# A change to a kernel

A Trainium2 kernel in raw Bass. Each change is traced through the code before it is run; then its result is given, and at the end why.

## The inputs

From the reference program:

~~~python
D_MODEL = 1024
BATCH = 1
SEQ = 512
DEPTH = 2
CONV_CH = D_MODEL // 2
CONV_WIDTH = 31
SGU_CH = D_MODEL // 2
SGU_GROUPS = 8
SGU_GROUP_CH = SGU_CH // SGU_GROUPS
SGU_CHUNK = 128
EVEN_IN = 2 * CONV_CH + 2 * SGU_CH
ATTN_GROUPS = ((128, 1), (512, 4), (2048, 16))
N_ATTN_GROUPS = len(ATTN_GROUPS)
HEADS_PER_GROUP = 8
HEAD_DIM = 128
ATTN_WIDTH = HEADS_PER_GROUP * HEAD_DIM
ODD_IN = N_ATTN_GROUPS * 3 * ATTN_WIDTH
ATTN_BLOCK = 128
ROT_DIM = HEAD_DIM // 4
ROPE_THETA = 500000.0
FFN_HIDDEN = ((-(-8 * D_MODEL // 3) + 255) // 256) * 256
N_EVEN = (DEPTH + 1) // 2
N_ODD = DEPTH // 2
DN_ALPHA = (2.0 * DEPTH) ** 0.25
DN_BETA = (8.0 * DEPTH) ** -0.25
LN_EPS = 1e-5
kernel_name = 'hybrid_conv_sgu_dilated_attn_deepnorm'
_drawn_inputs = setup_inputs
def setup_inputs(seed: int = 0) -> dict:
    key = jax.random.key(seed)
    ks = jax.random.split(key, 20)
    f32 = jnp.float32
    def nrm(k, shape, scale):
        return jax.random.normal(k, shape, f32) * scale
    x = jax.random.normal(ks[0], (BATCH, SEQ, D_MODEL), f32)
    positions = jnp.broadcast_to(jnp.arange(SEQ, dtype=jnp.int32), (BATCH, SEQ))
    ev_w_in = nrm(ks[1], (N_EVEN, D_MODEL, EVEN_IN), D_MODEL ** -0.5)
    ev_conv_w = nrm(ks[2], (N_EVEN, CONV_WIDTH, CONV_CH), CONV_WIDTH ** -0.5)
    ev_conv_b = nrm(ks[3], (N_EVEN, CONV_CH), 0.02)
    ev_conv_ln_g = 1.0 + nrm(ks[4], (N_EVEN, CONV_CH), 0.05)
    ev_conv_ln_b = nrm(ks[5], (N_EVEN, CONV_CH), 0.02)
    ev_sgu_ln_g = 1.0 + nrm(ks[6], (N_EVEN, SGU_CH), 0.05)
    ev_sgu_ln_b = nrm(ks[7], (N_EVEN, SGU_CH), 0.02)
    ev_w_spatial = nrm(ks[8], (N_EVEN, SGU_GROUPS, SGU_CHUNK, SGU_CHUNK), SGU_CHUNK ** -0.5)
    ev_b_spatial = 1.0 + nrm(ks[9], (N_EVEN, SGU_GROUPS, SGU_CHUNK), 0.1)
    ev_w_out = nrm(ks[10], (N_EVEN, CONV_CH + SGU_CH, D_MODEL), DN_BETA * (CONV_CH + SGU_CH) ** -0.5)
    od_w_qkv = nrm(ks[11], (N_ODD, D_MODEL, ODD_IN), D_MODEL ** -0.5)
    od_w_out = nrm(ks[12], (N_ODD, ATTN_WIDTH, D_MODEL), DN_BETA * ATTN_WIDTH ** -0.5)
    ffn_w_gate = nrm(ks[13], (DEPTH, D_MODEL, FFN_HIDDEN), D_MODEL ** -0.5)
    ffn_w_up = nrm(ks[14], (DEPTH, D_MODEL, FFN_HIDDEN), D_MODEL ** -0.5)
    ffn_w_down = nrm(ks[15], (DEPTH, FFN_HIDDEN, D_MODEL), DN_BETA * FFN_HIDDEN ** -0.5)
    ln_g = 1.0 + nrm(ks[16], (DEPTH, 2, D_MODEL), 0.05)
    ln_b = nrm(ks[17], (DEPTH, 2, D_MODEL), 0.02)
    return {'x': x, 'positions': positions,
            'ev_w_in': ev_w_in, 'ev_conv_w': ev_conv_w, 'ev_conv_b': ev_conv_b,
            'ev_conv_ln_g': ev_conv_ln_g, 'ev_conv_ln_b': ev_conv_ln_b,
            'ev_sgu_ln_g': ev_sgu_ln_g, 'ev_sgu_ln_b': ev_sgu_ln_b,
            'ev_w_spatial': ev_w_spatial, 'ev_b_spatial': ev_b_spatial, 'ev_w_out': ev_w_out,
            'od_w_qkv': od_w_qkv, 'od_w_out': od_w_out,
            'ffn_w_gate': ffn_w_gate, 'ffn_w_up': ffn_w_up, 'ffn_w_down': ffn_w_down,
            'ln_g': ln_g, 'ln_b': ln_b}
def setup_inputs(seed=0):
    import zlib
    import numpy as np
    out = dict(_drawn_inputs(seed))
    spreads = {}
    factors = {'ev_conv_b': 8.0,
     'ev_conv_ln_g': 6.241,
     'ev_conv_ln_b': 25.919,
     'ev_sgu_ln_g': 8.0,
     'ev_sgu_ln_b': 43.976,
     'ev_b_spatial': 3.469}
    for name, (base, spread) in spreads.items():
        noise = np.random.default_rng([zlib.crc32(name.encode()), seed]).standard_normal(out[name].shape)
        drawn = base * np.exp(spread * noise) if base else spread * noise
        out[name] = __import__('jax').numpy.asarray(drawn.astype(out[name].dtype))
    for name, factor in factors.items():
        out[name] = (out[name] * factor).astype(out[name].dtype)
    return out
~~~

## The kernel

This version passes the check below. Parts that the changes do not touch are left out, as marked.

~~~python
from contextlib import ExitStack
import numpy as np
import concourse.bass as bass
from concourse import mybir
F32 = mybir.dt.float32
F32R = mybir.dt.float32r
I32 = mybir.dt.int32
ACT = mybir.ActivationFunctionType
ALU = mybir.AluOpType
AXX = mybir.AxisListType.X
P = 128
D_MODEL = 1024
SEQ = 512
TILES = SEQ // P
# ... lines 15 to 23 left out
ROT = DH // 4
ROPE_THETA = 500000.0
NG = 3
DIL = 4
FFN = 2816
KF = FFN // P
# ... lines 30 to 32 left out
MASKED = -3.0e38
SHIFT_TILES = TILES - 1
SCALED_PARTS = 5
SLAB = 1024
RING = 4
N_IN, N_OUT, N_UP, N_DOWN, N_ATT = 16, 8, 2 * KF, KF, 72
# ... lines 39 to 41 left out
S_DOWN0 = S_UP0 + N_UP
S_ATT = S_DOWN0 + N_DOWN
# ... lines 44 to 50 stand in the diff
V_SLABS = NG * 4
TURN_SLABS = QK_SLABS + V_SLABS
BLOCKS_A = 2 * TILES - 1
BLOCKS = BLOCKS_A + 2 * TILES
PLAIN_TILES = 2
UNITS = KF - PLAIN_TILES
HALF = SEQ // 2
WARM_PRODUCTS = 10
KH = KD // 2
HT_FIRST = 3
HT_RING = 9
# ... lines 62 to 64 left out
MT = P // DIL
# ... lines 66 to 78 left out
    own = np.where(row >= col, 0.0, MASKED)
# ... lines 80 to 86 left out
    half = ROT // 2
# ... lines 88 to 91 left out
def trunk(nc, x, positions, ev_w_in, ev_conv_w, ev_conv_b, ev_conv_ln_g, ev_conv_ln_b, ev_sgu_ln_g,
# ... lines 93 to 95 left out
    with ctx:
        def sb(name, shape, dt=F32, scope=ctx):
            return scope.enter_context(nc.sbuf_tensor(name, shape, dt))
        def sem(name):
            return ctx.enter_context(nc.semaphore(name))
# ... lines 101 to 104 left out
        w_stage = [stage[:, j, :] for j in range(RING)]
        w_hi = [sb(f"w_hi{j}", [P, SLAB], F32R) for j in range(RING)]
        w_lo = [sb(f"w_lo{j}", [P, SLAB], F32R) for j in range(RING)]
# ... lines 108 to 123 left out
        pq = ctx.enter_context(nc.psum_tensor("pq", [P, 8, 512], F32))
# ... lines 125 to 140 left out
        with ExitStack() as s:
            ht = sb("ht", [P, KF, SEQ], F32, s)
            hr_hi = sb("hr_hi", [P, HT_FIRST, SEQ], F32R, s)
            hr_lo = sb("hr_lo", [P, HT_FIRST, SEQ], F32R, s)
            xs_hi = sb("xs_hi", [P, 3, KH, HALF], F32R, s)
            xs_lo = sb("xs_lo", [P, 3, KH, HALF], F32R, s)
            sums = sb("sums", [P, 3, SEQ], F32, s)
            gate = sb("gate", [P, 2, SEQ], F32, s)
# ... lines 149 to 152 left out
            def ht_rows(k):
                slot = k % HT_RING
                if slot < HT_FIRST:
                    return hr_hi[:, slot, :], hr_lo[:, slot, :]
# ... lines 157 to 162 stand in the diff
            pos_i = ones[:, :].bitcast(I32)
        with ExitStack() as s:
# ... lines 165 to 180 left out
            m_den = sb("m_den", [P, QUAD, TILES], F32, s)
# ... lines 182 to 187 stand in the diff
        w_loaded = [sem(f"w_loaded{j}") for j in range(RING)]
        w_hi_ready = sem("w_hi_ready")
        w_lo_ready = sem("w_lo_ready")
        w_used = sem("w_used")
# ... lines 192 to 234 left out
        acc_done = sem("acc_done")
# ... lines 236 to 261 left out
        s12_lo_set = sem("s12_lo_set")
        s3_lo_set = sem("s3_lo_set")
        d_lo_set = sem("d_lo_set")
        a1_used = sem("a1_used")
        s12_used = sem("s12_used")
        s3_used = sem("s3_used")
        p3_done = sem("p3_done")
        d_used = sem("d_used")
# ... lines 270 to 277 left out
        gate_set = sem("gate_set")
# ... lines 279 to 284 stand in the diff
        near_done = sem("near_done")
# ... lines 286 to 321 left out
        def plain(slab):
            return slab - sum(min(max(slab - up - RING, 0), N_UP - RING) for up in (S_UP0, S_UP1))
# ... lines 324 to 369 left out
        def head_rows(head):
            t_hi, t_lo = (ot_hi, ot_lo) if head < QUAD else (xt_hi, xt_lo)
# ... lines 372 to 374 left out
        class Link:
            def __init__(self, eng, which):
                self.eng, self.sem, self.n = eng, which, 0
            def mark(self, ins):
                ins.then_inc(self.sem, 1)
                self.n = self.n + 1
# ... lines 381 to 386 stand in the diff
            def cols(w, c):
# ... lines 388 to 390 left out
            def rows(w, k):
                return chunks(w)[:, k:k + 1, :]
# ... lines 393 to 404 left out
            if S_ATT <= slab < S_OUT1:
                turn, n = divmod(slab - S_ATT, TURN_SLABS)
                if n < QK_SLABS:
                    return cols(od_w_qkv[0], (n // 2 % NG * 3 + n % 2) * HEADS + turn * QUAD + n // (2 * NG))
                g, a = divmod(n - QK_SLABS, 4)
                return square(od_w_qkv[0], 2 * a, (g * 3 + 2) * HEADS * DH + turn * QUAD * DH)
            if S_DOWN0 <= slab < S_ATT:
# ... lines 412 to 419 stand in the diff
            def load_view(slab, turns, view):
                slot = slab % RING
                behind_units = [(up // S_UP1, slab - up - N_UP) for up in (S_UP0, S_UP1)
                                if up + N_UP <= slab < up + N_UP + RING]
                if behind_units:
                    layer, j = behind_units[0]
# ... lines 426 to 432 stand in the diff
            def load_ln(e, layer, which):
                if e:
                    sp.wait_ge(x_normed, 2 * SHIFT_TILES * e)
                    sp.wait_ge(x_normed_end, 2 * e)
                if e == 2:
                    sp.wait_ge(qk_set, HEADS * NG)
# ... lines 439 to 441 left out
            sp.dma_start(ident[:, :], ident_in).then_inc(ident_loaded, 16)
            for i in range(TILES):
                sp.dma_start(x_res[:, i, :], x[0, i * P:(i + 1) * P, :]).then_inc(x_loaded[i], 16)
# ... lines 445 to 465 left out
            def load_up(first, layer):
# ... lines 467 to 471 left out
                with sp.Fori(2, N_UP // RING) as t:
                    for j in range(RING):
                        slot = (first + j) % RING
# ... lines 475 to 498 stand in the diff
            for half in range(2):
                cols = slice(half * 512, (half + 1) * 512)
                sp.wait_ge(x_normed_end, 2 * 3 + half + 1)
                sp.dma_start(out[0, SHIFT_TILES * P:SEQ, cols], x_res[:, SHIFT_TILES, cols]).then_inc(out_stored, 16)
            sp.wait_ge(out_stored, 16 * (TILES + 1))
        @block.gpsimd
        def _(pool):
# ... lines 506 to 508 left out
            def split_low(slab, turns=0):
                pool.wait_ge(w_hi_ready, plain(slab) + 1 + RING * turns)
                pool.tensor_tensor(w_lo[slab % RING][:, :], w_stage[slab % RING][:, :],
                                   w_hi[slab % RING][:, :].bitcast(F32), ALU.subtract).then_inc(w_lo_ready, 1)
# ... lines 513 to 517 left out
            def norm(e, following):
                if e < 3:
                    split_low(following)
                add_shift(e, 0)
                add_shift(e, 1)
                if e < 3:
                    split_low(following + 1)
                add_shift(e, 2)
                if e < 3:
                    split_low(following + 2)
                    if e in (0, 2):
                        keep_x(e, following)
                    else:
                        split_low(following + 3)
# ... lines 532 to 559 left out
            def feed_forward(down, e):
                with pool.Fori(0, N_DOWN // RING) as t:
                    for j in range(RING):
                        split_low(down + j, t)
# ... lines 564 to 577 stand in the diff
                pe.wait_ge(w_lo_ready, plain(slab) + 1 + RING * turns)
            def columns(slab, bank, tiles=(0, TILES)):
                hi, lo = (w[slab % RING][:, :].rearrange("p (k n) -> p k n", n=P) for w in (w_hi, w_lo))
# ... lines 581 to 591 left out
            def columns_behind_norm(first, banks, e):
                pe.wait_ge(xt_set, 2 * TILES * (e + 1) + 4)
                for j, bank in enumerate(banks):
                    slab_ready(first + j)
                    columns(first + j, bank, (0, 2))
                    if j == 1:
                        turn_x(e + 1, 2)
                        turn_x(e + 1, 3)
# ... lines 600 to 611 stand in the diff
                    if e and i < SHIFT_TILES:
                        pe.wait_ge(x_normed, 2 * ((e - 1) * SHIFT_TILES + i) + half + 1)
                    elif e:
# ... lines 615 to 746 left out
            def finish_tiles(e, slab, rows):
                for j in range(3):
                    slab_ready(slab + j)
                for i in range(TILES):
                    for j, (t_hi, t_lo) in enumerate(rows):
                        last = both_halves(slab + j, t_hi, t_lo, i, False, j == 2)
                        if i == TILES - 1:
                            last.then_inc(w_used, 1)
                            if j < 2 and e < 3:
                                turn_x(e + 1, j)
                    if i < TILES - 1:
                        last.then_inc(acc_done, 1)
            for k in range(CC):
                pe.wait_ge(mixlo_set, CC + k + 1)
# ... lines 761 to 766 stand in the diff
                b11 = [t[:, 0:KH, lo_half] for t in (xt_hi, xt_lo)]
# ... lines 768 to 771 left out
                def block_product(bank, slot, half, x_block, first):
                    if slot is None:
                        hi, lo = (half_chunks(t[:, 0, 2 * half:2 * half + 2, :].rearrange("p k n -> p (k n)"))
                                  for t in (xs_hi, xs_lo))
                    else:
                        hi, lo = (half_chunks(w[(up + slot) % RING][:, half * 512:(half + 1) * 512]) for w in (w_hi, w_lo))
                    o = bank[:, lo_half]
                    for k in range(KH):
                        pe.matmul(o, hi[:, k, :], x_block[0][:, k, :], start=(first and k == 0), stop=False,
                                  skip_group_check=True)
# ... lines 782 to 830 left out
                columns(up + 3, 5).then_inc(w_used, 1)
# ... lines 832 to 843 left out
                difference(last, last % 2)
# ... lines 845 to 850 stand in the diff
                        pe.wait_ge(hid_set, done + KF - 1)
                        whole_rows(down, *ht_rows(0), first=True, banks_read=(hid_set, done + KF))
                    else:
                        whole_rows(down + k, *ht_rows(k))
                pe.wait_ge(ht_set, done + KF)
# ... lines 856 to 998 left out
        def _(act):
            def split_high(slab, turns=0):
                act.wait_ge(w_loaded[slab % RING], 16 * (slab // RING + 1) + 16 * turns)
                behind_units = [(up // S_UP1, slab - up - N_UP) for up in (S_UP0, S_UP1)
                                if up + N_UP <= slab < up + N_UP + RING]
                if behind_units:
                    layer, j = behind_units[0]
# ... lines 1006 to 1018 stand in the diff
                    if e == 1:
                        squares, values_in = ht[:, 2 * i:2 * i + 2, :], tile_banks(i)
# ... lines 1021 to 1043 left out
                def split(j):
                    if e < 3:
                        split_high(following + j)
# ... lines 1047 to 1060 stand in the diff
                root(2)
                split(1)
# ... lines 1063 to 1157 left out
            def feed_forward(layer, up, down, e):
# ... lines 1159 to 1204 left out
                def keep_q2(u, par):
                    act.wait_ge(q2_done, base + u + 1)
                    act.wait_ge(hid_set, done + u + 1)
                    act.activation(gate[:, par, 0:HALF], unit_banks(par)[1][:, 0:HALF], ACT.Copy).then_inc(q2_kept_set, 1)
                def keep_z(u, par, static=None):
# ... lines 1210 to 1212 left out
                    act.activation(z_kept[:, :], unit_banks(par)[2][:, 0:HALF], ACT.Copy).then_inc(z_kept_set, 1)
                def unit_gate(u, par):
                    act.wait_ge(c12_set, base + u + 1)
                    act.activation(gate[:, par, :], gate[:, par, :], ACT.Silu).then_inc(gate_set, 1)
                def high_ht(k):
                    act.wait_ge(hid_set, done + k + 1)
                    if k >= HT_RING:
                        act.wait_ge(w_used, plain(down + k - HT_RING) + 1)
# ... lines 1221 to 1226 stand in the diff
                    keep_q2(u + 1, 1 - par)
                    if static is None or static < UNITS - 2:
# ... lines 1229 to 1231 left out
                    if static == UNITS - 2:
# ... lines 1233 to 1239 stand in the diff
                high_a1(0, 0, 0)
                high_x(2, xs_hi[:, 1, :, :], x_v, -1.0)
# ... lines 1242 to 1246 left out
                act.wait_ge(w_used, plain(up) + RING)
# ... lines 1248 to 1253 left out
                with act.Fori(0, (UNITS - 4) // 2) as t:
                    for j in range(2):
                        unit_step(2 * t + 1 + j, 1 - j)
# ... lines 1257 to 1262 stand in the diff
                high_ht(2)
                unit_gate(last, last % 2)
                split_high(down + 3)
# ... lines 1266 to 1396 left out
        def _(dve):
            link = Link(dve, dve_link)
            def x_low(e, i):
                for half in range(2):
                    n = 2 * TILES * e + 2 * i + half + 1
                    dve.wait_ge(xt_hi_set, n)
# ... lines 1403 to 1410 stand in the diff
                summed = halves(x_res[:, i, :]) if final_tile(e, i) else banks
                link.mark(dve.scalar_tensor_tensor(out=summed, in0=halves(x_res[:, i, :]), scalar=ALPHA, in1=banks,
                                                   op0=ALU.mult, op1=ALU.subtract if e % 2 else ALU.add,
# ... lines 1414 to 1417 left out
            def norm_gain(e, i):
# ... lines 1419 to 1429 left out
                dve.scalar_tensor_tensor(out=banks, in0=banks, scalar=neg_mean[:, i:i + 1], in1=halves(norm_g[:, :]),
                                         op0=ALU.add, op1=ALU.mult).then_inc(x_gained, 1)
# ... lines 1432 to 1434 left out
            def norm_end(e, i):
# ... lines 1436 to 1439 left out
                for half in range(2):
# ... lines 1441 to 1456 stand in the diff
                norm_gain(e, 2)
                norm_scale(e, 2)
                norm_in(e, 3)
                norm_gain(e, 3)
                norm_end(e, 3)
                low(2)
                low(3)
# ... lines 1464 to 1621 left out
            def feed_forward(layer, up, e):
# ... lines 1623 to 1700 left out
                def corner_22(u, par):
# ... lines 1702 to 1704 left out
                    dve.tensor_tensor(bank_u[:, HALF:SEQ], bank_u[:, 0:HALF], z_kept[:, :], ALU.add).then_inc(c22_set, 1)
                def corner_12(u, par):
                    dve.wait_ge(p3_done, base + u + 1)
                    dve.tensor_tensor(gate[:, par, HALF:SEQ], u_kept[:, par, :], unit_banks(par)[2][:, 0:HALF], ALU.add
                                      ).then_inc(c12_set, 1)
                def unit_hidden(u, par):
                    dve.wait_ge(gate_set, done + PLAIN_TILES + u + 1)
                    dve.wait_ge(c22_set, base + u + 1)
                    dve.wait_ge(d_used, base + u + 1)
                    dve.tensor_tensor(ht[:, bass.ds(u + PLAIN_TILES, 1), :].rearrange("p a n -> p (a n)"),
                                      unit_banks(par)[0], gate[:, par, :], ALU.mult).then_inc(hid_set, 1)
                def low_ht(k):
# ... lines 1717 to 1722 stand in the diff
                    low_s12(u + 1)
# ... lines 1724 to 1729 left out
                    if more:
                        sum31(u + 2, par, None if static is None else static + 2)
# ... lines 1732 to 1738 stand in the diff
                    unit_hidden(u, par)
# ... lines 1740 to 1757 left out
                with dve.Fori(0, (UNITS - 4) // 2) as t:
                    for j in range(2):
                        unit_step(2 * t + 1 + j, 1 - j)
# ... lines 1761 to 1766 stand in the diff
                for k in range(2, KF):
                    low_ht(k)
                    if layer == 0 and k in (8, 9, 10, 11):
# ... lines 1770 to 1925 left out
~~~

## The check

Each version is built for the chip and then run in the instruction-level simulator with its race detector on. The run must end, and the outputs must be finite and agree with the reference within bounds. A version can fail by a data race, a semaphore race, a deadlock, NaN or inf, wrong values, a read of memory that it has not written, or a refusal by the build. The simulator fills memory that was never written with NaN and refuses most reads of bytes that still belong to an earlier tile. The race detector takes semaphore waits and drains, with what follows from them, as order. Queue order serves between TensorE's matmuls and transposes, except in the row-tile case below; on another engine it does not order a compute instruction's write after an earlier compute instruction's read, whatever the distance. It also counts as data races, when nothing orders them, two engines on one PSUM bank and 32-partition quadrant, reads included; two matmuls from different row tiles of one tiling mode into one bank and quadrant; and two Pool instructions in which different Q7 cores both read or both write the same 16 partitions, the cores being counted from each operand's start partition. A wait on an engine's compute instruction covers its earlier compute instructions. Most reads of SBUF or PSUM bytes last written under another tensor's name are refused, padding included.

## Change 1, to the kernel above

~~~diff
--- before.py
+++ after.py
@@ -44,7 +44,14 @@
 S_OUT1 = S_ATT + N_ATT
 S_UP1 = S_OUT1 + N_OUT
 S_DOWN1 = S_UP1 + N_UP
-N_SLABS = S_DOWN1 + N_DOWN
+PAIRS = KF // 2
+FRONT_ROWS = 2
+SUM4_SLABS = (PAIRS + 1) // 2
+S_REST = S_DOWN1 + 2 * PAIRS
+S_SUM4 = S_REST + FRONT_ROWS
+S_ROWS = S_SUM4 + SUM4_SLABS
+N_SLABS = S_ROWS + PAIRS - FRONT_ROWS
+OP_SLOTS = 4
 QUAD = 4
 TURNS = HEADS // QUAD
 QK_SLABS = QUAD * NG * 2
@@ -157,6 +164,19 @@
                 n, half = divmod(slot - HT_FIRST, 2)
                 chunks = slice(2 * half, 2 * half + 2)
                 return tuple(t[:, n, chunks, :].rearrange("p k n -> p (k n)") for t in (xs_hi, xs_lo))
+            def pair_blocks(j):
+                return ht[:, 2 * j:2 * j + 2, :].rearrange("p a (b n) -> p (a b) n", n=HALF)
+            def pair_sums(j):
+                return sums[:, :, :].rearrange("p a n -> p (a n)").rearrange("p (s b n) -> p s b n", s=2, n=HALF)[:, j % 2, :, :]
+            def op_slot(slot):
+                if slot == 0:
+                    return tuple(t[:, 0:2, :].rearrange("p a n -> p (a n)") for t in (hr_hi, hr_lo))
+                return tuple(t[:, (1, 0, 2)[slot - 1], :, :].rearrange("p k n -> p (k n)") for t in (xs_hi, xs_lo))
+            def op_pair(j):
+                return op_slot(j % OP_SLOTS)
+            def op_row(m):
+                half = slice((m % 2) * 512, (m % 2) * 512 + 512)
+                return tuple(t[:, half] for t in op_slot((PAIRS - OP_SLOTS + m // 2) % OP_SLOTS))
             x_r1, x_v, x_t4, x_t3 = (ht_room(10 + 2 * n, 2) for n in range(4))
             x_kept = ht_room(18, 4)
             rot_tmp = gate[:, 0, :].rearrange("p (n t) -> p n t", n=4)
@@ -182,6 +202,7 @@
             m_fac = sb("m_fac", [P, QUAD, TILES], F32, s)
             fac_tok = sb("fac_tok", [P, TILES, QUAD], F32, s)
             fac_far = sb("fac_far", [P, DIL, QUAD], F32, s)
+            t_rows = nc.dram_tensor("t_rows", (2 * PAIRS + SUM4_SLABS, P, SLAB), F32, kind="Internal").ap()
             v_rows = nc.dram_tensor("v_rows", (TURNS, SEQ, QUAD * DH), F32, kind="Internal").ap()
             far_rows = nc.dram_tensor("far_rows", (TURNS, SEQ * 2 * QUAD), F32, kind="Internal").ap()
             fac_rows = nc.dram_tensor("fac_rows", (TURNS, SEQ * QUAD), F32, kind="Internal").ap()
@@ -279,6 +300,17 @@
         hid_set = sem("hid_set")
         hthi_set = sem("hthi_set")
         ht_set = sem("ht_set")
+        t_copied = sem("t_copied")
+        t_two = sem("t_two")
+        t_three = sem("t_three")
+        t_four = sem("t_four")
+        h_sum_set = sem("h_sum_set")
+        h_four_set = sem("h_four_set")
+        op_hi_set = sem("op_hi_set")
+        op_lo_set = sem("op_lo_set")
+        m_done = sem("m_done")
+        m_kept_set = sem("m_kept_set")
+        corner_set = sem("corner_set")
         qk_copied = sem("qk_copied")
         qk_set = sem("qk_set")
         rot_read = sem("rot_read")
@@ -381,6 +413,15 @@
                 return self.n
             def wait(self, value=None):
                 self.eng.wait_ge(self.sem, self.n if value is None else value)
+        def row_blocks(slab):
+            if S_SUM4 <= slab < S_ROWS:
+                q = slab - S_SUM4
+                return ht[:, 4 * q + 1:min(4 * q + 4, KF):2, 0:HALF]
+            return pair_blocks(row_pair(slab))[:, 0:4:3, :]
+        def slab_width(slab):
+            return SLAB // 2 if slab == S_ROWS - 1 else SLAB
+        def row_pair(slab):
+            return slab - S_REST if slab < S_SUM4 else slab - S_ROWS + FRONT_ROWS
         def slab_view(slab):
             def chunks(w):
                 return w.rearrange("(k p) n -> p k n", p=P)
@@ -412,8 +453,12 @@
                 return rows(ffn_w_down[0], slab - S_DOWN0)
             if S_OUT1 <= slab < S_UP1:
                 return rows(od_w_out[0], slab - S_OUT1)
-            if slab >= S_DOWN1:
-                return rows(ffn_w_down[1], slab - S_DOWN1)
+            if S_DOWN1 <= slab < S_REST:
+                return t_rows[slab - S_DOWN1].unsqueeze(1)
+            if S_SUM4 <= slab < S_ROWS:
+                return t_rows[2 * PAIRS + slab - S_SUM4][:, 0:slab_width(slab)].unsqueeze(1)
+            if slab >= S_REST:
+                return rows(ffn_w_down[1], 2 * row_pair(slab) + 1)
             raise ValueError("this slab is addressed in its loop")
         @block.sync
         def _(sp):
@@ -426,7 +471,7 @@
                     sp.wait_ge(d_lo_set if j % 2 else s4_set, layer * UNITS + UNITS - 1 + j // 2)
                 elif slab >= RING:
                     sp.wait_ge(w_lo_ready, plain(slab - RING) + 1 + RING * turns)
-                dst = w_stage[slot][:, :].rearrange("p (k n) -> p k n", k=view.shape[1])
+                dst = w_stage[slot][:, 0:slab_width(slab)].rearrange("p (k n) -> p k n", k=view.shape[1])
                 sp.dma_start(dst, view).then_inc(w_loaded[slot], 16)
             def load(slab):
                 load_view(slab, 0, slab_view(slab))
@@ -475,24 +520,26 @@
                         sp.wait_ge(d_lo_set if j % 2 else s4_set, base + 2 * t - 3 + j // 2)
                         sp.dma_start(w_stage[slot].rearrange("p (k n) -> p k n", n=P),
                                      gate_up[j % 2][:, :, 2 * t + j // 2, :]).then_inc(w_loaded[slot], 16)
-            def load_down(first, layer, e):
+            def load_down(first, layer, e, end):
+                if layer:
+                    sp.wait_ge(t_four, 16 * PAIRS)
                 load(first)
                 load(first + 1)
                 load_ln(e, layer, 1)
-                for slab in range(first + 2, first + N_DOWN):
+                for slab in range(first + 2, end):
                     load(slab)
             load_up(S_UP0, 0)
             for q in range(TILES):
                 sp.dma_start(pos_i[q * ROT:(q + 1) * ROT], positions[:, q * P:(q + 1) * P].partition_broadcast(ROT)
                              ).then_inc(rot_loaded, 16)
-            load_down(S_DOWN0, 0, 1)
+            load_down(S_DOWN0, 0, 1, S_ATT)
             for slab in range(S_ATT, S_OUT1):
                 load(slab)
             load_ln(2, 1, 0)
             for slab in range(S_OUT1, S_UP1):
                 load(slab)
             load_up(S_UP1, 1)
-            load_down(S_DOWN1, 1, 3)
+            load_down(S_DOWN1, 1, 3, N_SLABS)
             for i in range(SHIFT_TILES):
                 sp.wait_ge(x_normed, 2 * (3 * SHIFT_TILES + i + 1))
                 sp.dma_start(out[0, i * P:(i + 1) * P, :], x_res[:, i, :]).then_inc(out_stored, 16)
@@ -564,14 +611,41 @@
                 for slab in range(down + N_DOWN // RING * RING, down + N_DOWN):
                     split_low(slab)
                 norm(e, down + N_DOWN)
+            def block_sums(j, step):
+                left, right = slice(0, 512), slice(512, SLAB)
+                upper, lower = (ffn_w_down[1][(2 * j + n) * P:(2 * j + n + 1) * P, :] for n in range(2))
+                both, own = t_rows[2 * j], t_rows[2 * j + 1]
+                four = t_rows[2 * PAIRS + j // 2][:, (j % 2) * 512:(j % 2) * 512 + 512]
+                if step == 0:
+                    pool.dma_start(own, upper).then_inc(t_copied, 16)
+                elif step == 1:
+                    pool.dma_start(both.rearrange("p (a n) -> p a n", a=2),
+                                   lower[:, right].unsqueeze(1).broadcast_to([P, 2, 512])).then_inc(t_copied, 16)
+                    pool.dma_start(four, lower[:, left]).then_inc(t_copied, 16)
+                elif step == 2:
+                    pool.wait_ge(t_copied, 48 * (j + 1))
+                    pool.dma_start(both.rearrange("p (a n) -> p a n", a=2),
+                                   upper[:, right].unsqueeze(1).broadcast_to([P, 2, 512]), accum_op=ALU.add
+                                   ).then_inc(t_two, 16)
+                elif step == 3:
+                    pool.dma_start(own[:, right], upper[:, left], accum_op=ALU.add).then_inc(t_two, 16)
+                elif step == 4:
+                    pool.wait_ge(t_two, 32 * (j + 1))
+                    pool.dma_start(both[:, left], upper[:, left], accum_op=ALU.add).then_inc(t_three, 16)
+                else:
+                    pool.wait_ge(t_three, 16 * (j + 1))
+                    pool.dma_start(four, both[:, left], accum_op=ALU.add).then_inc(t_four, 16)
             feed_forward(S_DOWN0, 1)
-            with pool.Fori(0, N_ATT // RING - 1) as t:
-                for j in range(RING):
-                    split_low(S_ATT + RING + j, t)
+            for n, slab in enumerate(range(S_ATT + RING, S_OUT1)):
+                split_low(slab)
+                if n < 6 * PAIRS:
+                    block_sums(*divmod(n, 6))
             for slab in range(S_OUT1, S_UP1):
                 split_low(slab)
             norm(2, S_UP1)
-            feed_forward(S_DOWN1, 3)
+            for slab in range(S_DOWN1, S_DOWN1 + RING):
+                split_low(slab)
+            norm(3, N_SLABS)
         @block.tensor
         def _(pe):
             def slab_ready(slab, turns=0):
@@ -600,12 +674,12 @@
                 pe.wait_ge(xt_set, 2 * TILES * (e + 2))
                 for j, bank in enumerate(banks):
                     columns(first + j, bank, (2, TILES)).then_inc(w_used, 1)
-            def tokens(slab, base, width, bank, t_hi, t_lo, tile, first, end):
+            def tokens(slab, base, width, bank, t_hi, t_lo, tile, first, end, resumed=False):
                 hi, lo = (w[slab % RING][:, base:base + width] for w in (w_hi, w_lo))
                 o = bank[:, 0:width]
-                pe.matmul(o, t_hi[:, tile * P:(tile + 1) * P], hi, start=first, stop=False)
-                pe.matmul(o, t_hi[:, tile * P:(tile + 1) * P], lo, start=False, stop=False)
-                return pe.matmul(o, t_lo[:, tile * P:(tile + 1) * P], hi, start=False, stop=end)
+                pe.matmul(o, t_hi[:, tile * P:(tile + 1) * P], hi, start=first, stop=False, skip_group_check=resumed)
+                pe.matmul(o, t_hi[:, tile * P:(tile + 1) * P], lo, start=False, stop=False, skip_group_check=resumed)
+                return pe.matmul(o, t_lo[:, tile * P:(tile + 1) * P], hi, start=False, stop=end, skip_group_check=resumed)
             def turn_x(e, i):
                 for half in range(2):
                     bank = turn_bank(e, i, half)
@@ -761,6 +835,78 @@
                 if k == 0:
                     whole_rows(S_OUT0 + 4, mix_hi[:, 0, :], mix_lo[:, 0, :])
             finish_tiles(0, S_OUT0 + 5, [(mix_hi[:, row, :], mix_lo[:, row, :]) for row in (1, 2, 3)])
+            def down_by_blocks(down, done):
+                def product(slab, side, t_hi, t_lo, part, tile, right, first=False, end=False, resumed=False):
+                    cols = slice(part * HALF, (part + 1) * HALF)
+                    for r in range(2):
+                        last = tokens(slab, 512 * side, 512, pq[:, 2 * (tile + r) + right, :], t_hi[:, cols], t_lo[:, cols],
+                                      r, first, end, resumed)
+                    return last
+                for j in range(PAIRS):
+                    both, own = down + 2 * j, down + 2 * j + 1
+                    op, first, end = op_pair(j), j == 0, j == PAIRS - 1
+                    def by_three(): return product(both, 0, *op, 2, 0, 1, first, end)
+                    def by_two(): return product(both, 1, *op, 0, 0, 0, first, end)
+                    def by_own(): return product(own, 0, *op, 3, 2, 0, first, end)
+                    def by_own_two(): return product(own, 1, *op, 1, 2, 1, first, end)
+                    slab_ready(both)
+                    pe.wait_ge(op_lo_set, 2 * j + 1)
+                    if not end:
+                        by_three()
+                        by_two().then_inc(w_used, 1)
+                        slab_ready(own)
+                        pe.wait_ge(op_lo_set, 2 * j + 2)
+                        if first:
+                            pe.wait_ge(hid_set, done + KF)
+                        by_own()
+                        by_own_two().then_inc(w_used, 1)
+                        continue
+                    slab_ready(own)
+                    pe.wait_ge(op_lo_set, 2 * j + 2)
+                    by_own()
+                    by_three().then_inc(m_done, 1)
+                    by_own_two().then_inc(m_done, 1)
+                    by_two().then_inc(w_used, 2)
+                def rows_ready(slab):
+                    slab_ready(slab)
+                    pe.wait_ge(op_lo_set, 2 * PAIRS + slab - S_REST + 1)
+                def plain_rows(slab):
+                    rows_ready(slab)
+                    if slab == S_REST:
+                        pe.wait_ge(corner_set, 1)
+                    op = op_row(slab - S_REST)
+                    product(slab, 0, *op, 1, 2, 0, resumed=True)
+                    if slab == S_REST:
+                        pe.wait_ge(corner_set, 2)
+                    product(slab, 1, *op, 0, 2, 1, resumed=True).then_inc(w_used, 1)
+                for slab in range(S_REST, S_SUM4):
+                    plain_rows(slab)
+                pe.wait_ge(corner_set, 4)
+                for slab in range(S_SUM4, S_ROWS):
+                    rows_ready(slab)
+                    t_hi, t_lo = op_row(slab - S_REST)
+                    if slab < S_ROWS - 1:
+                        product(slab, 0, t_hi, t_lo, 0, 0, 0, resumed=True)
+                        product(slab, 1, t_hi, t_lo, 1, 0, 0, resumed=True).then_inc(w_used, 1)
+                        continue
+                    for r in range(2):
+                        last = tokens(slab, 0, 512, pq[:, 2 * r, :], t_hi, t_lo, r, False, True, True)
+                        last.then_inc(w_used if r else acc_done, 1)
+                for slab in range(S_ROWS, N_SLABS - 3):
+                    plain_rows(slab)
+                for slab in range(N_SLABS - 3, N_SLABS):
+                    rows_ready(slab)
+                for r in range(2):
+                    for slab in range(N_SLABS - 3, N_SLABS):
+                        t_hi, t_lo = op_row(slab - S_REST)
+                        for side in range(2):
+                            part = slice((1 - side) * HALF, (2 - side) * HALF)
+                            last = tokens(slab, 512 * side, 512, pq[:, 2 * (2 + r) + side, :], t_hi[:, part], t_lo[:, part],
+                                          r, False, slab == N_SLABS - 1, True)
+                        if r:
+                            last.then_inc(w_used, 1)
+                    if r == 0:
+                        last.then_inc(acc_done, 1)
             def feed_forward(layer, up, down, e):
                 done, base = layer * KF, layer * UNITS
                 lo_half, hi_half = slice(0, HALF), slice(HALF, SEQ)
@@ -845,6 +991,10 @@
                 remainder_21(last - 1, 1 - last % 2)
                 remainder_12(last, last % 2, None)
                 remainder_21(last, last % 2, None)
+                if layer:
+                    pe.wait_ge(hid_set, done + KF - 1)
+                    down_by_blocks(down, done)
+                    return
                 for k in range(KF - 3):
                     pe.wait_ge(ht_set, done + k + 1)
                     if k == 0:
@@ -1006,13 +1156,15 @@
                     act.wait_ge((a1_used, s12_used, s3_used, d_used)[j], (layer + 1) * UNITS - (j == 3))
                 elif slab >= RING:
                     act.wait_ge(w_used, plain(slab - RING) + 1 + RING * turns)
-                act.activation(w_hi[slab % RING][:, :], w_stage[slab % RING][:, :], ACT.Copy).then_inc(w_hi_ready, 1)
+                width = slab_width(slab)
+                act.activation(w_hi[slab % RING][:, 0:width], w_stage[slab % RING][:, 0:width], ACT.Copy
+                               ).then_inc(w_hi_ready, 1)
             def x_high(e, i):
                 for half in range(2):
                     act.wait_ge(xt_turned, 2 * TILES * e + 2 * i + half + 1)
                     act.activation(x_columns(e, xt_hi, half, i), x_turned(e, turn_bank(e, i, half)[:, :]), ACT.Copy
                                    ).then_inc(xt_hi_set, 1)
-            def norm(e, following):
+            def norm(e, following, between=None):
                 def squares_of(i):
                     n = e * TILES + i
                     act.wait_ge(row_summed, n + 1)
@@ -1047,14 +1199,20 @@
                 split(0)
                 squares_of(0)
                 root(0)
+                if between:
+                    between(0)
                 scale(0)
                 squares_of(1)
                 root(1)
+                if between:
+                    between(1)
                 if e == 3:
                     act.wait_ge(x_scaled, SCALED_PARTS * e + 2)
                     act.wait_ge(ln_loaded[e], 32)
                     act.activation(tile_banks(0), halves(norm_g[:, :]), ACT.Copy).then_inc(gain_copied, 1)
                 scale(1)
+                if between:
+                    between(2)
                 high(0)
                 squares_of(2)
                 high(1)
@@ -1221,6 +1379,32 @@
                     elif k >= HT_FIRST:
                         act.wait_ge(d_used, base + UNITS)
                     act.activation(ht_rows(k)[0], ht[:, k, :], ACT.Copy).then_inc(hthi_set, 1)
+                def high_sums(j):
+                    act.wait_ge(h_sum_set, 2 * j + 2)
+                    if j >= OP_SLOTS:
+                        act.wait_ge(w_used, plain(down + 2 * (j - OP_SLOTS) + 1) + 1)
+                    elif j == 1:
+                        act.wait_ge(s12_used, base + UNITS)
+                    elif j:
+                        act.wait_ge(d_used, base + UNITS)
+                    act.activation(op_pair(j)[0][:, 0:3 * HALF].rearrange("p (b n) -> p b n", n=HALF), pair_sums(j), ACT.Copy
+                                   ).then_inc(op_hi_set, 1)
+                def high_own(j):
+                    act.wait_ge(hid_set, done + 2 * j + 1)
+                    act.activation(op_pair(j)[0][:, 3 * HALF:4 * HALF], pair_blocks(j)[:, 1, :], ACT.Copy
+                                   ).then_inc(op_hi_set, 1)
+                def high_row(slab):
+                    split_high(slab)
+                    m = slab - S_REST
+                    if m < 2 * OP_SLOTS:
+                        act.wait_ge(w_used, plain(down + 2 * (PAIRS - OP_SLOTS + m // 2) + 1) + 1)
+                    else:
+                        act.wait_ge(w_used, plain(slab - 2 * OP_SLOTS) + 1)
+                    src = row_blocks(slab)
+                    if slab < S_SUM4 or slab >= S_ROWS:
+                        act.wait_ge(h_four_set, row_pair(slab) + 1)
+                    act.activation(op_row(m)[0][:, 0:src.shape[1] * HALF].rearrange("p (b n) -> p b n", n=HALF), src, ACT.Copy
+                                   ).then_inc(op_hi_set, 1)
                 def unit_step(u, par, static=None):
                     high_d(u, par, static)
                     high_s12(u + 1)
@@ -1233,7 +1417,8 @@
                         high_d(u + 1, 1 - par, static + 1)
                     keep_u(u + 1, 1 - par)
                     if static == UNITS - 2:
-                        high_ht(0)
+                        if not layer:
+                            high_ht(0)
                         split_high(down)
                     unit_gate(u, par)
                 high_x(1, xs_hi[:, 0, :, :], x_r1)
@@ -1257,6 +1442,32 @@
                 for u in range(UNITS - 3, UNITS - 1):
                     unit_step(u, u % 2, u)
                 last = UNITS - 1
+                if layer:
+                    high_sums(0)
+                    split_high(down + 1)
+                    high_own(0)
+                    unit_gate(last, last % 2)
+                    split_high(down + 2)
+                    split_high(down + 3)
+                    high_sums(1)
+                    high_own(1)
+                    for j in range(2, PAIRS):
+                        split_high(down + 2 * j)
+                        split_high(down + 2 * j + 1)
+                        high_sums(j)
+                        high_own(j)
+                    for slab in range(S_REST, S_SUM4):
+                        high_row(slab)
+                    for n, (dst, bank) in enumerate(((sums[:, 0:2, :], 1), (gate[:, :, :], 5))):
+                        act.wait_ge(m_done, n + 1)
+                        act.activation(dst, pq[:, bank:bank + 3:2, :], ACT.Copy).then_inc(m_kept_set, 1)
+                    for slab in range(S_SUM4, S_ROWS + 3):
+                        high_row(slab)
+                    def between(n):
+                        for slab in ((S_ROWS + 3,), (S_ROWS + 4,), range(S_ROWS + 5, N_SLABS))[n]:
+                            high_row(slab)
+                    norm(e, N_SLABS, between)
+                    return
                 high_ht(1)
                 split_high(down + 1)
                 split_high(down + 2)
@@ -1403,8 +1614,10 @@
                     dve.tensor_tensor(x_columns(e, xt_lo, half, i), x_turned(e, turn_bank(e, i, half)[:, :]),
                                       x_columns(e, xt_hi, half, i).bitcast(F32), ALU.subtract).then_inc(xt_set, 1)
             def norm_in(e, i):
-                if i < TILES - 1:
-                    dve.wait_ge(acc_done, e * (TILES - 1) + i + 1)
+                if e == 3 and i == 1:
+                    dve.wait_ge(w_used, plain(S_ROWS))
+                elif i < TILES - 1:
+                    dve.wait_ge(acc_done, e * (TILES - 1) + i + (e < 3 or i == 0))
                 else:
                     dve.wait_ge(w_used, plain((S_UP0, S_ATT, S_UP1, N_SLABS)[e]))
                 banks = tile_banks(i)
@@ -1441,16 +1654,22 @@
                     cols = slice(half * 512, (half + 1) * 512)
                     dve.scalar_tensor_tensor(out=x_res[:, i, cols], in0=tile_banks(1 if e == 3 else i)[:, half, :], scalar=rstd[:, i:i + 1],
                                              in1=norm_b[:, cols], op0=ALU.mult, op1=ALU.add).then_inc(x_normed_end, 1)
-            def norm(e):
+            def norm(e, between=None):
                 def low(i):
                     if e < 3:
                         x_low(e + 1, i)
                 norm_in(e, 0)
+                if between:
+                    between(0)
                 norm_gain(e, 0)
                 norm_scale(e, 0)
                 norm_in(e, 1)
+                if between:
+                    between(1)
                 norm_gain(e, 1)
                 norm_scale(e, 1)
+                if between:
+                    between(2)
                 norm_in(e, 2)
                 low(0)
                 low(1)
@@ -1717,6 +1936,94 @@
                     dve.wait_ge(hthi_set, done + k + 1)
                     hi, lo = ht_rows(k)
                     dve.tensor_tensor(lo, ht[:, k, :], hi.bitcast(F32), ALU.subtract).then_inc(ht_set, 1)
+                def low_slab(slab):
+                    width = slab_width(slab)
+                    dve.wait_ge(w_hi_ready, plain(slab) + 1)
+                    dve.wait_ge(w_lo_ready, plain(slab))
+                    dve.tensor_tensor(w_lo[slab % RING][:, 0:width], w_stage[slab % RING][:, 0:width],
+                                      w_hi[slab % RING][:, 0:width].bitcast(F32), ALU.subtract).then_inc(w_lo_ready, 1)
+                def sums_of(j):
+                    blocks, room = pair_blocks(j), pair_sums(j)
+                    dve.wait_ge(hid_set, done + 2 * j + 2)
+                    if j < 2:
+                        dve.wait_ge(s3_lo_set, base + UNITS)
+                        dve.wait_ge(s12_lo_set, base + UNITS)
+                    else:
+                        dve.wait_ge(op_lo_set, 2 * (j - 2) + 1)
+                    dve.tensor_tensor(room[:, 0:2, :], blocks[:, 1:3, :], blocks[:, 0:1, :].broadcast_to([P, 2, HALF]),
+                                      ALU.subtract).then_inc(h_sum_set, 1)
+                    dve.wait_ge(h_sum_set, 2 * j + 1)
+                    dve.tensor_tensor(room[:, 2, :], room[:, 1, :], blocks[:, 1, :], ALU.add).then_inc(h_sum_set, 1)
+                def fourth_sum(j):
+                    blocks, room = pair_blocks(j), pair_sums(j)
+                    dve.wait_ge(h_sum_set, 2 * j + 2)
+                    dve.tensor_tensor(blocks[:, 0, :], blocks[:, 3, :], room[:, 2, :], ALU.subtract).then_inc(h_four_set, 1)
+                def low_sums(j):
+                    hi, lo = (t[:, 0:3 * HALF].rearrange("p (b n) -> p b n", n=HALF) for t in op_pair(j))
+                    dve.wait_ge(op_hi_set, 2 * j + 1)
+                    dve.tensor_tensor(lo, pair_sums(j), hi.bitcast(F32), ALU.subtract).then_inc(op_lo_set, 1)
+                def low_own(j):
+                    hi, lo = (t[:, 3 * HALF:4 * HALF] for t in op_pair(j))
+                    dve.wait_ge(op_hi_set, 2 * j + 2)
+                    dve.tensor_tensor(lo, pair_blocks(j)[:, 1, :], hi.bitcast(F32), ALU.subtract).then_inc(op_lo_set, 1)
+                def low_row(slab):
+                    low_slab(slab)
+                    m = slab - S_REST
+                    src = row_blocks(slab)
+                    hi, lo = (t[:, 0:src.shape[1] * HALF].rearrange("p (b n) -> p b n", n=HALF) for t in op_row(m))
+                    if slab < S_SUM4 or slab >= S_ROWS:
+                        dve.wait_ge(h_four_set, row_pair(slab) + 1)
+                    dve.wait_ge(op_hi_set, 2 * PAIRS + m + 1)
+                    dve.tensor_tensor(lo, src, hi.bitcast(F32), ALU.subtract).then_inc(op_lo_set, 1)
+                def corners(n):
+                    left, right = ((pq[:, 4 * b + side:4 * b + side + 3:2, :] for b in (1, 0)) for side in range(2))
+                    (c11, c21), (c12, c22) = left, right
+                    both = sums[:, 0:2, :]
+                    if n == 0:
+                        dve.wait_ge(m_kept_set, 1)
+                        dve.tensor_tensor(both, c11, both, ALU.subtract).then_inc(corner_set, 1)
+                    elif n == 1:
+                        dve.wait_ge(corner_set, 1)
+                        dve.wait_ge(m_kept_set, 2)
+                        dve.scalar_tensor_tensor(out=c12, in0=both, scalar=-1.0, in1=c12, op0=ALU.mult, op1=ALU.subtract
+                                                 ).then_inc(corner_set, 1)
+                    elif n == 2:
+                        dve.wait_ge(w_used, plain(S_REST))
+                        dve.wait_ge(corner_set, 1)
+                        dve.tensor_tensor(c21, c21, both, ALU.add).then_inc(corner_set, 1)
+                    else:
+                        dve.wait_ge(corner_set, 3)
+                        dve.scalar_tensor_tensor(out=c22, in0=c21, scalar=-1.0, in1=gate[:, :, :], op0=ALU.mult,
+                                                 op1=ALU.subtract).then_inc(corner_set, 1)
+                def down_by_blocks():
+                    sums_of(1)
+                    low_own(0)
+                    corner_12(last, last % 2)
+                    unit_hidden(last, last % 2)
+                    fourth_sum(0)
+                    low_sums(1)
+                    low_own(1)
+                    fourth_sum(1)
+                    sums_of(2)
+                    for j in range(2, PAIRS):
+                        low_slab(S_DOWN1 + 2 * j)
+                        fourth_sum(j)
+                        if j < PAIRS - 1:
+                            sums_of(j + 1)
+                        low_slab(S_DOWN1 + 2 * j + 1)
+                        low_sums(j)
+                        low_own(j)
+                    for slab in range(S_REST, S_SUM4):
+                        low_row(slab)
+                    for n in range(4):
+                        corners(n)
+                    for slab in range(S_SUM4, S_ROWS + 3):
+                        low_row(slab)
+                    def between(n):
+                        for slab in ((S_ROWS + 3,), (S_ROWS + 4,), range(S_ROWS + 5, N_SLABS))[n]:
+                            low_row(slab)
+                    dve.wait_ge(corner_set, 4)
+                    norm(3, between)
                 def unit_step(u, par, static=None):
                     sum4(u + 1, 1 - par)
                     low_d(u, par)
@@ -1732,7 +2039,8 @@
                         sum2(u + 2, par)
                     else:
                         low_d(u + 1, 1 - par, static + 1)
-                        low_ht(0)
+                        if not layer:
+                            low_ht(0)
                     corner_12(u, par)
                     if not more:
                         corner_22(u + 1, 1 - par)
@@ -1761,6 +2069,11 @@
                 for u in range(UNITS - 3, UNITS - 1):
                     unit_step(u, u % 2, u)
                 last = UNITS - 1
+                if layer:
+                    sums_of(0)
+                    low_sums(0)
+                    down_by_blocks()
+                    return
                 low_ht(1)
                 corner_12(last, last % 2)
                 unit_hidden(last, last % 2)
~~~

### Trace

1. Inventory in diff order.
- Constants: `N_SLABS` and the `S_REST`/`S_SUM4`/`S_ROWS` ranges replace `S_DOWN1 + N_DOWN`.
- Helpers: `pair_blocks`, `pair_sums`, `op_slot`, `op_pair` and `op_row` are views of ht, sums, hr_hi/lo and xs_hi/lo.
- DRAM tensor `t_rows` and eleven semaphores (`t_copied` to `corner_set`) are added.
- `row_blocks`, `slab_width`, `row_pair` and `slab_view` address the new slabs.
- SP: `load_view` takes a width, and `load_down` takes an end and waits on `t_four`.
- Pool: `block_sums` issues DMAs, the attention loop is unrolled, and layer 1 low splits stop after four slabs.
- PE: `tokens` takes `resumed`; `down_by_blocks` writes all eight banks of pq.
- ACT: `high_sums`, `high_own`, `high_row`, the copies of banks 1,3 and 5,7, and `between` in norm.
- DVE: `norm_in` waits, `low_slab`, `sums_of`, `fourth_sum`, `low_row`, `corners`, `down_by_blocks`.

2. Slab numbers. KF is 22, so PAIRS is 11 and SUM4_SLABS is 6. With 16+8+44+22+72+8+44 slabs before it, `S_DOWN1` is 214, `S_REST` 236, `S_SUM4` 238, `S_ROWS` 244 and `N_SLABS` 253. `row_pair` gives 0,1 for 236,237 and 2..10 for 244..252. For the last sum slab, 243, `ht[:, 21:22:2, 0:HALF]` has one block and `slab_width` is 512, which agree.

3. DMA sums in DRAM. For j=0 three copies are issued, then `pool.wait_ge(t_copied, 48 * (j + 1))` asks for 48, the full count of everything issued. The next waits are `t_two` 32 and `t_three` 16, also full counts. For j=10 they are 528, 352 and 176. Accumulation is issued from gpsimd, which the Trainium skill's DMA page requires. Each accumulate into the same bytes follows a full completion wait: `both[:, left]` is first touched at step 2 and again at step 4 after `t_two`. n runs 0..67 and 66 steps are used, so all pairs finish. SP waits `t_four` 176 before loading. Closed.

4. Low splits. Pool splits 214..217, and DVE `low_slab` starts at j=2 with 218, where plain is 138. Its `w_lo_ready` wait for 138 is met once 217 is counted. It then marks 139, and later slabs follow on one engine. w_lo overwrite is covered through `w_hi_ready`, since ACT waited on `w_used` for slab-4.

5. Algebra. Name ht blocks A11, A21, A12, A22 for pair_blocks 0..3 (first index the token half). Then room is A21-A11, A12-A11, A12+A21-A11. `both` holds B11+B12+B22 and B12+B22; `own` holds B11 and B11+B12. The PSUM sums before correction are:
- banks 4,6: P1 = A21·B11 (`by_own`, tile 2, right 0)
- banks 1,3: P2 = (A12+A21-A11)(B11+B12+B22) (`by_three`)
- banks 0,2: P3 (`by_two`)
- banks 5,7: P4 = (A12-A11)(B11+B12) (`by_own_two`).

The output on banks 5,7 must be A21·B12+A22·B22, which is P2-P1-P4 plus the later fourth-sum product. So step n==0 of `corners` has to read banks 4,6 as `c11`, giving P1-P2 in sums.

6. Which banks does `corners` really take? The line is `left, right = ((pq[:, 4 * b + side:...:2, :] for b in (1, 0)) for side in range(2))`. The inner objects are generators, whose bodies have not run when the outer is unpacked. `side` is a variable of the outer generator. Unpacking two targets takes both values and then asks for a third, so the outer ends with side at 1. Only the next line, `(c11, c21), (c12, c22) = left, right`, runs the bodies. Both therefore see side = 1.
- left: b=1 gives `pq[:, 5:8:2]`, b=0 gives `pq[:, 1:4:2]`.
- right: the same two.

`c11` is banks 5,7 and not 4,6; `c21` is banks 1,3 and not 0,2. The slices are in range and no shape complains.

7. Ordering of that wrong read. In the last pair PE issues `by_own()`, `by_three().then_inc(m_done, 1)`, `by_own_two().then_inc(m_done, 1)`, `by_two()`. ACT copies banks 1,3 after `m_done` 1 and raises `m_kept_set` to 1. It copies banks 5,7 after `m_done` 2. DVE `corners(0)` waits only `m_kept_set` 1. That covers `by_own` and `by_three`, which would suffice for banks 4,6, but not `by_own_two`, which writes banks 5,7. Could an earlier DVE wait cover it? `low_row(236)` and `low_row(237)` depend on ACT `high_row`. Its waits reach `w_used` for slabs 232 and 233 (pair 9) and for pair 7's `own`. The `op_lo_set`/`op_hi_set` counts concern operands. None reaches pair 10's `by_own_two`. So the DVE read of banks 5,7 is unordered with the PE writes there, and with ACT's read of the same banks after `m_done` 2. Both are conflicts by bank and quadrant under the PSUM page of the Trainium skill.

8. Values, too. Even in a lucky order sums would get P4-P2, `corners(1)` would work from it, and `corners(2)` would read and rewrite banks 1,3, leaving banks 0,2 uncorrected. PE's `plain_rows(236)` waits `corner_set` 1 before banks 4,6 and 2 before banks 5,7, fitting the intended banks only.

9. Remaining places. `fourth_sum` overwrites block 0 after `h_sum_set` 2j+2, which covers both readers. `sums_of(j)` reuses room j-2 after `op_lo_set` 2(j-2)+1, and that low split itself waited for ACT's read. `op_slot` reuse in `high_sums(j)` waits for pair j-4's own slab; for j=4 that is slab 215. In `norm_in`, e=3, i=1 waits plain(S_ROWS), i.e. the end of slab 243, and i=2 waits `acc_done` 11: 9 earlier, one from slab 243 and one from the last group, total 11. Operands of `corners` are one PSUM and one SBUF input in each form except n==1, where `in0=both` is SBUF. All are legal for VectorE. The SBUF total and semaphore total cannot be formed from the printed lines.

10. Weighing. The late-bound `side` is fixed when the kernel is built. It makes the first corner instruction read banks 5,7 with no wait on pair 10's writer or on ACT's copy. The missing order exists on every schedule, and a detector based on waits should report it before outputs are compared. Wrong values stand behind it. The forecast is a data race on PSUM banks 5 and 7.

Verdict before the run: it fails with a data race (chance of passing: 4 in 100).

### Result

The version failed with a data race.

~~~text
PsumBankConflict: PSUM bank conflict (core 0): DVE READ(pq) and the earlier PE WRITE(pq) both use PSUM bank 5, partitions 0-31, and nothing orders them: the earlier instruction is PE instruction #7602 and engine DVE is only synchronized with PE instructions through #7599.
Prior Instruction I-6865 :  PE Matmult out=[dt.float32@pq_set+2560:[[4096, 128], [1, 512]]] in=[dt.float32r@w_hi3_set+512:[[1024, 128], [1, 512]], dt.float32r@xs_lo_set+256:[[3072, 128], [1, 128]]] start_tensor_calc=False stop_tensor_calc=True tile_size=(128, 128) tile_position=(0, 0) 
Current Instruction I-10540 : DVE TensorTensor wait:S[m_kept_set]>=1 out=[dt.float32@sums_set:[[1536, 128], [1, 1024]]] in=[dt.float32@pq_set+2560:[[4096, 128], [1024, 2], [1, 512]], dt.float32@sums_set:[[1536, 128], [1, 1024]]] op=AluOpType.subtract  update:S[corner_set]++1
~~~

## Trying a fix

Steps 6 and 7 found this: I-10540 is `corners(0)`, whose `c11` starts at bank 5 (`pq_set+2560`) under `m_kept_set` 1. PE #7602, the prior instruction, belongs to pair 10's `by_own_two`; DVE's order stops at #7599. Each `side` must be taken when its pair is formed.

~~~diff
--- before.py
+++ after.py
@@ -1977,5 +1977,5 @@
                     dve.tensor_tensor(lo, src, hi.bitcast(F32), ALU.subtract).then_inc(op_lo_set, 1)
                 def corners(n):
-                    left, right = ((pq[:, 4 * b + side:4 * b + side + 3:2, :] for b in (1, 0)) for side in range(2))
+                    left, right = ([pq[:, 4 * b + side:4 * b + side + 3:2, :] for b in (1, 0)] for side in range(2))
                     (c11, c21), (c12, c22) = left, right
                     both = sums[:, 0:2, :]
~~~

The inner lists are built while `side` is 0 and then 1, so `c11`, `c21`, `c12`, `c22` become banks 4,6, 0,2, 5,7 and 1,3. The existing waits cover their writers, and the block algebra then gives all four corners. No count or space changes. What remains is a fault that the early stop hid, in the last corners, the row slabs or the interleaved norm, whose left-out lines cannot be checked. Chance of passing: 84 in 100.

The patched version passed the check.

The pass confirms the bank selection: with each `side` taken while its list is built, the existing waits cover every corner, and the outputs agree. The one-line patch cures the fault, adds no wait and gives up nothing of the change. It also shows that no second fault visible to the check was hidden behind the early stop. It does not show behaviour on a chip, where the patched version was not run. No other printed line has the same slip.

## Why change 1 failed

The rule is the language's: an inner generator's body runs when it is consumed, and reads the outer generator's variable as it stands then. Before the change nothing needed protecting here, since `corners` is new.

The Trainium skill's PSUM page makes two engines on one bank and quadrant a hardware error with bad reads. On a chip the collision needs the accesses to overlap in time, and the values would be wrong even without overlap (not run).

The trace in hindsight. Steps 6 and 7 decided it, and the run of the patched version bears them out. Step 9 is false in "except n==1, where `in0=both` is SBUF": that form too has one SBUF input, `sums`, and one PSUM input, `c12`; its verdict of legal operands stands. Step 9 also speaks of "both readers" of block 0, but in the printed lines only the first subtraction of `sums_of` reads it before `fourth_sum` overwrites it; the wait covers that one. Step 3 says that `both[:, left]` is first touched at step 2; that holds for the accumulates only, since the copy at step 1 already writes both halves of `both`, and the `t_copied` wait covers it. The other numbers recount: 214, 236, 238, 244, 253; 48, 528, 352, 176; 138; 11. The wrong values of step 8 follow from the code but were not run. The algebra of step 5 is borne out by the outputs of the patched version, whose pass also settles the space and semaphore totals left open in step 9.

To carry over. When operands are unpacked from nested generator expressions, work out when the inner bodies run and which value the outer loop variable has then, compute each PSUM bank from it, and hold it against the wait that covers that bank's writer.
